# A change to a kernel

A Trainium2 kernel in Tile. Each change is traced through the code before it is run; then its result is given, and at the end why.

## The inputs

From the reference program:

~~~python
D_MODEL = 1024
BATCH = 1
SEQ = 512
DEPTH = 2
N_MIXERS = 2
EPS = 1e-6
SSM_EXPAND = 2
SSM_D_INNER = SSM_EXPAND * D_MODEL
SSM_HEAD_DIM = 64
SSM_HEADS = SSM_D_INNER // SSM_HEAD_DIM
SSM_GROUPS = 8
SSM_HEADS_PER_GROUP = SSM_HEADS // SSM_GROUPS
SSM_STATE = 128
SSM_CONV = 4
SSM_CHUNK = 128
SSM_BC_DIM = SSM_GROUPS * SSM_STATE
SSM_CONV_DIM = SSM_D_INNER + 2 * SSM_BC_DIM
SSM_IN_DIM = SSM_D_INNER + SSM_CONV_DIM + SSM_HEADS
ATT_HEAD_DIM = 64
ATT_Q_HEADS = D_MODEL // ATT_HEAD_DIM
ATT_KV_HEADS = 4
ATT_GQA = ATT_Q_HEADS // ATT_KV_HEADS
ATT_WIDTH = ATT_Q_HEADS * ATT_HEAD_DIM
ATT_KV_WIDTH = ATT_KV_HEADS * ATT_HEAD_DIM
ATT_IN_DIM = 2 * ATT_WIDTH + 2 * ATT_KV_WIDTH
WINDOW = 128
ATT_BLOCK = 128
ROPE_THETA = 500000.0
ROPE_DIM = ATT_HEAD_DIM // 4
N_SSM_LAYERS = (DEPTH + 1) // 2
N_ATT_LAYERS = DEPTH // 2
CHUNK = 64
D_CONV = D_MODEL // 2
N_CONV_GROUPS = 4
CONV_WIDTH = 31
D_POOL = D_MODEL // 2
POOL_WINDOWS = (2, 4, 8, 16)
HG_HEADS = 8
HG_DV = HG_DK
def setup_inputs(seed=0):
    out = dict(first_inputs(seed))
    for name, value in second_inputs(seed + 1).items():
        if name != "x":
            out[name + "_2"] = value
    return out
def setup_inputs(seed=0):
    import zlib
    import numpy as np
    out = dict(_drawn_inputs(seed))
    spreads = {}
    factors = {'att_sinks': 6.453,
     'cp_dw_b_2': 8.0,
     'cp_ln_g_2': 3.464,
     'cp_ln_b_2': 8.0,
     'cp_pool_scale_2': 2.769,
     'hg_gn_g_2': 3.843}
    for name, (base, spread) in spreads.items():
        noise = np.random.default_rng([zlib.crc32(name.encode()), seed]).standard_normal(out[name].shape)
        drawn = base * np.exp(spread * noise) if base else spread * noise
        out[name] = __import__('jax').numpy.asarray(drawn.astype(out[name].dtype))
    for name, factor in factors.items():
        out[name] = (out[name] * factor).astype(out[name].dtype)
    return out
~~~

## The kernel

This version passes the check below. Parts that the changes do not touch are left out, as marked.

~~~python
from contextlib import ExitStack
import numpy as np
import concourse.bass as bass
import concourse.tile as tile
from concourse import mybir
from concourse.bass_utils import run_bass_kernel_spmd
F32 = mybir.dt.float32
F32R = mybir.dt.float32r
AF = mybir.ActivationFunctionType
ALU = mybir.AluOpType
AX = mybir.AxisListType
PSUM = bass.MemoryType.PSUM
P = 128
T = 512
NK = 8
NEG = -1.0e30
# ... lines 17 to 23 left out
    def tile(self, shape, dtype, tag, name):
        banks = self.share[tag]
        b = banks[self.turn[tag] % len(banks)]
        self.turn[tag] += 1
        return self.pool.tile(shape, dtype, tag=f"bank{b}", name=name)
# ... lines 29 to 34 left out
        self.cx = cx
# ... lines 36 to 49 left out
        self.cx.nc.sync.dma_start(out=t[:, :n], in_=ap)
# ... lines 51 to 85 left out
def mmk(cx, out, w, nk, xs, k0=0, first=True, last=True, m=P, a=0, half=None):
# ... lines 87 to 92 left out
def outer(cx, outs, ws, xs, half=None):
# ... lines 94 to 97 left out
def split_scaled(cx, hi, lo, x, g):
    nc = cx.nc
    nc.scalar.activation(out=hi, in_=x, func=AF.Copy, scale=g)
# ... lines 101 to 115 left out
def xpair(cx, k):
    hi = cx.cp.tile([P, T], F32R, tag=f"xh{k}", name=f"xh{k}")
    lo = cx.cp.tile([P, T], F32R, tag=f"xl{k}", name=f"xl{k}")
    return hi, lo
class Norm:
    def __init__(self, cx, n, dim, add, apart=True, quick=False):
        self.cx, self.n, self.dim, self.eng, self.apart, self.quick = cx, n, dim, add, apart, quick
# ... lines 123 to 128 left out
        cx, nc = self.cx, self.cx.nc
# ... lines 130 to 143 left out
    def columns(self, x, at, c0, n):
        for c in range(c0, c0 + n):
            self.cx.nc.tensor.matmul(
                out=self.ps[:, at + c : at + c + 1], lhsT=x[:, c * P : (c + 1) * P],
                rhs=self.cx.ones[:, 0:1], start=True, stop=True,
            )
    def begin(self, half=None, tag="mm"):
        cx = self.cx
        c0, n = (0, 4) if half is None else (2 * half, 2)
        self.ps = cx.ps.tile([P, T], F32, tag=tag, name="ss")
# ... lines 154 to 159 left out
        cx, nc = self.cx, self.cx.nc
# ... lines 161 to 168 left out
    def spread(self, half=None, tag="mm"):
        cx = self.cx
        c0, n = (0, 4) if half is None else (2 * half, 2)
        ps2 = cx.ps.tile([P, T], F32, tag=tag, name="rsb")
        for c in range(n):
            cx.nc.tensor.matmul(
                out=ps2[:, c * P : (c + 1) * P], lhsT=self.r[:, c0 + c : c0 + c + 1].to_broadcast([P, P]),
                rhs=cx.ident, start=True, stop=True,
# ... lines 177 to 182 left out
class Normed:
    def __init__(self, cx, gain):
        self.cx, self.gain = cx, gain
        self.xs = [xpair(cx, k) for k in range(NK)]
        self.rs = cx.cp.tile([P, T], F32, tag="rs", name="rs")
        self.norm = Norm(cx, NK, 1024, cx.nc.vector, apart=False)
    def split(self, k, t=slice(0, T)):
        hi, lo = self.xs[k]
        split_scaled(self.cx, hi[:, t], lo[:, t], self.cx.X[k][:, t], self.gain(k))
    def split_all(self):
        for k in range(NK):
            self.split(k)
    def squares(self):
        for k in range(NK):
            self.norm.add(self.cx.X[k])
    def factors(self, tag="mm"):
        self.norm.begin(tag=tag)
        self.norm.sums()
        self.rcol = self.norm.r
    def spread(self, tag="mm"):
        self.cx.nc.scalar.copy(self.rs, self.norm.spread(tag=tag))
def mamba(cx):
    nc, sp = cx.nc, cx.sp
    with ExitStack() as es:
        lp, ps = cx.layer(es, "l0", mm=(0, 1, 2), tr=(3, 4), cb=(5,), seg=(6,), yd=(7,))
        nm = Normed(cx, lambda k: cx.v("pre_norm", k))
        xs, rs = nm.xs, nm.rs
        nm.split_all()
        H2 = 64
        (w,) = cx.w.next()
        ww = list(cx.w.next())
        pd = ps.tile([P, T], F32, tag="mm", name="pd")
        px = ps.tile([P, T], F32, tag="mm", name="pu")
        for k in range(NK):
            mmk(cx, pd[:H2], w, 1, xs, k, k == 0, k == NK - 1, m=H2, a=k)
            mmk(cx, px, ww[0], 1, xs, k, k == 0, k == NK - 1, a=k)
        ww = list(cx.w.next())
        nm.squares()
        nm.factors("tr")
        px1 = ps.tile([P, T], F32, tag="cb", name="pu")
        mmk(cx, px1, ww.pop(0), NK, xs)
        nm.spread("tr")
        def small(tag):
            where = {"sa": "z0", "sb": "z0", "sc": "z1", "sd": "z1", "dt": "hs", "acs": "hs"}[tag]
            return lp.tile([H2, T], F32, tag=where, name=tag, bufs=2)
        x_ = small("sa")
        nc.vector.tensor_tensor(out=x_, in0=pd[:H2], in1=rs[:H2], op=ALU.mult)
        nc.vector.tensor_scalar(
            out=x_, in0=x_, scalar1=cx.v("dt_bias", 0, H2), scalar2=None, op0=ALU.add
        )
        ab = small("sb")
        nc.vector.scalar_tensor_tensor(out=ab, in0=x_, scalar=-1.0, in1=x_, op0=ALU.mult, op1=ALU.min)
        e = small("sc")
        nc.scalar.activation(out=e, in_=ab, func=AF.Exp)
        den = small("sd")
        nc.vector.tensor_scalar(out=den, in0=e, scalar1=2.0, scalar2=None, op0=ALU.add)
        nc.vector.reciprocal(out=den, in_=den)
        nc.vector.tensor_tensor(out=e, in0=e, in1=den, op=ALU.mult)
        z2 = small("sb")
        nc.vector.tensor_tensor(out=z2, in0=e, in1=e, op=ALU.mult)
        pl = small("sd")
        nc.vector.tensor_scalar(out=pl, in0=z2, scalar1=1.0 / 15, scalar2=None, op0=ALU.mult)
        for c in (13, 11, 9, 7, 5, 3, 1):
            nc.vector.scalar_tensor_tensor(
                out=pl, in0=pl, scalar=1.0 / c, in1=z2 if c > 1 else e, op0=ALU.add, op1=ALU.mult
            )
        nc.vector.tensor_scalar(out=x_, in0=x_, scalar1=0.0, scalar2=None, op0=ALU.max)
        dt = small("dt")
        nc.vector.scalar_tensor_tensor(out=dt, in0=pl, scalar=2.0, in1=x_, op0=ALU.mult, op1=ALU.add)
        ea = sp.tile([H2, 1], F32, tag="ea", name="ea")
        nc.scalar.activation(out=ea, in_=cx.v("a_log", 0, H2), func=AF.Exp)
        a = small("sc")
        nc.vector.tensor_scalar(
            out=a, in0=dt, scalar1=ea[:, 0:1], scalar2=-1.0, op0=ALU.mult, op1=ALU.mult
        )
        acs = small("acs")
        for c in range(4):
            s = slice(c * P, (c + 1) * P)
            nc.vector.tensor_tensor_scan(
                out=acs[:, s], data0=cx.ones[:H2, :], data1=a[:, s], initial=0.0,
                op0=ALU.mult, op1=ALU.add,
            )
        R = lp.tile([72, T], F32R, tag="R", name="R")
        hi64 = lp.tile([H2, T], F32R, tag="z0", name="hi64", bufs=2)
        nc.scalar.copy(hi64, acs)
        nc.scalar.copy(R[0:32], acs[0:32])
        nc.vector.tensor_tensor(
# ... lines 270 to 275 stand in the diff
            out=N[32:64], in0=hi64[32:64].bitcast(F32), in1=acs[32:64], op=ALU.subtract
        )
        scr = cx.dp.tile([8, 32, P], F32, tag="scr", name="scr")
        for r in range(2):
            nc.sync.dma_start(
                out=scr[4 * r : 4 * r + 4].rearrange("c h s -> h c s"),
                in_=N[32 * r : 32 * r + 32].bitcast(F32).rearrange("h (c s) -> h c s", c=4),
            )
        dteT = small("sc")
        for c in range(3):
            s = slice(c * P, (c + 1) * P)
            nc.scalar.activation(
                out=dteT[:32, s], in_=acs[:32, s], func=AF.Exp, scale=-1.0,
                bias=acs[:32, c * P + P - 1 : c * P + P],
            )
        cdT = sp.tile([32, 2], F32, tag="cdT", name="cdT")
        cdd = sp.tile([32, 2, 32], F32, tag="cdd", name="cdd")
        for i in range(2):
            e0 = (i + 1) * P + P - 1
            nc.scalar.activation(out=cdT[:, i : i + 1], in_=acs[:32, e0 : e0 + 1], func=AF.Exp)
            nc.vector.tensor_scalar(
                out=cdd[:, i, :], in0=cx.ident[:32, :32], scalar1=cdT[:, i : i + 1], scalar2=None, op0=ALU.mult
            )
        tok = lp.tile([P, 288], F32, tag="tok", name="tok")
        dtk = tok[:, 0:128].rearrange("p (c h) -> p c h", c=4)
        dek = tok[:, 128:224].rearrange("p (c h) -> p c h", c=3)
        cdk = tok[:, 224:288].rearrange("p (c h) -> p c h", c=2)
        def token_rows():
            pt = ps.tile([P, T], F32, tag="tr", name="pt")
            for c in range(4):
                nc.tensor.transpose(pt[:, 32 * c : 32 * c + 32], dt[:32, c * P : (c + 1) * P], cx.ident[:32, :32])
            for c in range(3):
                nc.tensor.transpose(
                    pt[:, P + 32 * c : P + 32 * c + 32], dteT[:32, c * P : (c + 1) * P], cx.ident[:32, :32]
                )
            nc.tensor.matmul(out=pt[:, 224:288], lhsT=cx.ones[:32, :], rhs=cdd, start=True, stop=True)
            nc.scalar.copy(tok, pt[:, :288])
        cw = lp.tile([P, 160], F32, tag="cw", name="cw")
        at = cx.at["conv_w"]
        nc.vector.tensor_scalar(out=cw, in0=cx.vt[:, at : at + 160], scalar1=0.5, scalar2=None, op0=ALU.mult)
        Y = [None] * 16
        ny = Norm(cx, 16, 2048, nc.gpsimd)
        G = [dict() for _ in range(8)]
        def conv(g, which, w, vt):
            if w is None:
                pu = (px, px1)[vt]
            else:
                pu = ps.tile([P, T], F32, tag="mm", name="pu")
                mmk(cx, pu, w, NK, xs)
            u = lp.tile([P, T], F32, tag="u", name="u", bufs=2)
            nc.vector.tensor_tensor(out=u, in0=pu, in1=rs, op=ALU.mult)
            o = lp.tile([P, T], F32, tag=which, name=which, bufs=2)
            nc.scalar.activation(
                out=o, in_=u, func=AF.Identity, scale=cw[:, 4 * vt + 3 : 4 * vt + 4], bias=cw[:, 128 + vt : 129 + vt]
            )
            for j in (2, 1, 0):
                d = 3 - j
                nc.vector.scalar_tensor_tensor(
                    out=o[:, d:], in0=u[:, : T - d], scalar=cw[:, 4 * vt + j : 4 * vt + j + 1], in1=o[:, d:],
                    op0=ALU.mult, op1=ALU.add,
                )
            silu(cx, nc.vector, o, u)
            G[g][which] = o
        def gate(g, i, w):
            pu = ps.tile([P, T], F32, tag="mm", name="pu")
            mmk(cx, pu, w, NK, xs)
            o = lp.tile([P, T], F32, tag=f"z{i}", name=f"z{i}", bufs=2)
            nc.vector.scalar_tensor_tensor(out=o, in0=pu, scalar=0.5, in1=rs, op0=ALU.mult, op1=ALU.mult)
            u = lp.tile([P, T], F32, tag="u", name="th", bufs=2)
            silu(cx, nc.vector, o, u)
            G[g][f"z{i}"] = o
        def inputs(g, i, w):
            if i < 2:
                conv(g, f"x{i}", w, 2 * g + i)
            elif i == 2:
                conv(g, "B", w, 16 + g)
            elif i == 3:
                conv(g, "C", w, 24 + g)
            else:
                gate(g, i - 4, w)
        def tokens(g, i):
            d = G[g]
            p_ = ps.tile([P, T], F32, tag="tr", name="tr")
            for c in range(4):
                s = slice(c * P, (c + 1) * P)
                nc.tensor.transpose(p_[:, s], d[f"x{i}"][:, s], cx.ident)
            h0 = 4 * g + 2 * i
            if i == 0:
                d["xdt"] = lp.tile([P, 4, 4, 64], F32, tag="xdt", name="xdt", bufs=2)
                d["xde"] = lp.tile([P, 3, 4, 64], F32, tag="xde", name="xde", bufs=1)
            h = slice(2 * i, 2 * i + 2)
            nc.vector.tensor_tensor(
                out=d["xdt"][:, :, h, :],
                in0=p_.rearrange("p (c h q) -> p c h q", c=4, h=2),
                in1=dtk[:, :, h0 : h0 + 2, None].to_broadcast([P, 4, 2, 64]),
                op=ALU.mult,
            )
            nc.gpsimd.tensor_tensor(
                out=d["xde"][:, :, h, :],
                in0=d["xdt"][:, 0:3, h, :],
                in1=dek[:, :, h0 : h0 + 2, None].to_broadcast([P, 3, 2, 64]),
                op=ALU.mult,
            )
        def scores(g):
            d = G[g]
            p_ = ps.tile([P, T], F32, tag="cb", name="cb")
# ... lines 382 to 391 stand in the diff
            for c in range(3):
                s = slice(c * P, (c + 1) * P)
                nc.tensor.transpose(p_[:, s], d["B"][:, s], cx.ident)
            d["bt"] = lp.tile([P, 384], F32, tag="bt", name="bt", bufs=1)
            nc.scalar.copy(d["bt"], p_[:, :384])
        def states(g):
            d = G[g]
            hs = lp.tile([P, 3, 256], F32, tag="hs", name="hs", bufs=2)
            d["hs"] = hs
            for c in range(3):
                p_ = ps.tile([P, T], F32, tag="tr", name="st")
                nc.tensor.matmul(
                    out=p_[:, :256], lhsT=d["bt"][:, c * P : (c + 1) * P], rhs=d["xde"][:, c],
                    start=True, stop=True,
                )
                if c == 0:
                    nc.scalar.copy(hs[:, 0], p_[:, :256])
                else:
                    nc.gpsimd.tensor_tensor(
                        out=hs[:, c].rearrange("p (h q) -> p h q", h=4),
                        in0=hs[:, c - 1].rearrange("p (h q) -> p h q", h=4),
                        in1=cdk[:, c - 1, 4 * g : 4 * g + 4, None].to_broadcast([P, 4, 64]),
                        op=ALU.mult,
                    )
                    nc.vector.tensor_tensor(out=hs[:, c], in0=hs[:, c], in1=p_[:, :256], op=ALU.add)
# ... lines 417 to 448 stand in the diff
            for c in range(3):
                s = slice(c * P, (c + 1) * P)
                nc.tensor.matmul(
                    out=po[:, s], lhsT=d["hs"][:, c, 64 * h0 : 64 * h0 + 128],
                    rhs=d["C"][:, (c + 1) * P : (c + 2) * P], start=True, stop=True,
                )
            nc.vector.tensor_tensor(out=eb, in0=eb, in1=po[:, :384], op=ALU.mult)
            y = lp.tile([P, T], F32, tag="y", name=f"y{t}", bufs=17)
            nc.vector.scalar_tensor_tensor(
                out=y, in0=d[f"x{i}"], scalar=cx.v("ssm_d", t), in1=d["yd"], op0=ALU.mult, op1=ALU.add
            )
            nc.gpsimd.tensor_tensor(out=y[:, P:], in0=y[:, P:], in1=eb, op=ALU.add)
            nc.vector.tensor_tensor(out=y, in0=y, in1=d[f"z{i}"], op=ALU.mult)
            ny.add(y)
            Y[t] = y
        ys = []
        def gained(n):
            for t in range(len(ys), n):
                tag = ("xh" if t < 8 else "xl") + str(t % 8)
                hi = cx.cp.tile([P, T], F32R, tag=tag, name=f"yh{t}")
                lo = lp.tile([P, T], F32R, tag="y", name=f"yl{t}", bufs=17)
                split_scaled(cx, hi, lo, Y[t], cx.v("gate_norm", t))
                ys.append((hi, lo))
        out = []
        def early(i):
            if i % 2 == 0:
                w = cx.w.next()
                p_ = ps.tile([P, T], F32, tag="mm", name="po")
                out.append((p_, w))
                mmk(cx, p_, w[0], 8, ys, 0, True, False)
            else:
                p_, w = out[-1]
                mmk(cx, p_, w[1], 6, ys, 8, False, False)
        for g in range(9):
            for i in range(6):
                if g == 0 and i < 2:
                    inputs(0, i, None)
                elif g < 8:
                    if not ww:
                        ww = list(cx.w.next())
                    inputs(g, i, ww.pop(0))
                elif i < 4:
                    if i == 0:
                        gained(14)
                    early(i)
                if g > 0:
                    q = g - 1
                    if i == 0:
                        if q == 0:
                            token_rows()
                        scores(q)
                        tokens(q, 0)
                    elif i == 1:
                        tokens(q, 1)
                        btok(q)
                        decays(q, 0)
# ... lines 505 to 520 stand in the diff
            mmk(cx, p_, w[1], 2, ys, 14, False, True, a=6)
        rsy = lp.tile([P, T], F32, tag="z0", name="rsy", bufs=2)
        nc.scalar.copy(rsy, ny.finish(tag="tr"))
        held = {}
        def product(m, half=None):
            if m < 2:
                return out[m][0]
            if m not in held:
                held[m] = cx.w.next()
            n = T if half is None else T // 2
            p_ = ps.tile([P, n], F32, tag="mm", name="po")
            for i, w in enumerate(held[m]):
                mmk(cx, p_, w, 8, ys, 8 * i, i == 0, i == 1, half=half)
            return p_
        return post_norm(cx, lp, 0, product, rsy, ["x0", "x0", "x1", "x1", "B", "B", "C", "C"], {}, ("cb", "tr"))
def post_norm(cx, lp, layer, product, rsy, tags, bufs, psum, whole=6):
    nc = cx.nc
    norm = Norm(cx, NK, 1024, nc.vector, quick=True)
    out = [
        lp.tile([P, T], F32, tag=tags[m], name=f"o{m}", bufs=bufs.get(tags[m], 2)) for m in range(NK)
    ]
    def take(m, half=None):
        p_ = product(m, half)
        t = slice(0, T) if half is None else slice(256 * half, 256 * half + 256)
        if rsy is not None:
            nc.vector.tensor_tensor(out=out[m][:, t], in0=p_, in1=rsy[:, t], op=ALU.mult)
        else:
            nc.vector.tensor_copy(out[m][:, t], p_)
        norm.add(out[m][:, t] if rsy is not None or m == NK - 1 else p_, t, m == NK - 1)
    for m in range(whole):
        take(m)
    name, col = (("pre_norm", 8), ("norm_mix", 0))[layer]
    nm = Normed(cx, lambda k: cx.v(name, col + k))
    def update(half, r):
        t = slice(256 * half, 256 * half + 256)
        for m in range(NK):
            o, x = out[m][:, t], cx.X[m][:, t]
            nc.vector.scalar_tensor_tensor(
                out=o, in0=o, scalar=cx.v("post_norm", 8 * layer + m), in1=r[:, :256], op0=ALU.mult, op1=ALU.mult
            )
            nc.vector.tensor_tensor(out=x, in0=x, in1=o, op=ALU.add)
            if m % 2:
                hi, lo = (y[:, t] for y in nm.xs[m])
                nc.scalar.activation(out=hi, in_=x, func=AF.Copy, scale=nm.gain(m))
                nc.scalar.activation(out=o, in_=x, func=AF.Copy, scale=nm.gain(m))
                nc.gpsimd.tensor_tensor(out=lo, in0=o, in1=hi.bitcast(F32), op=ALU.subtract)
            else:
                nm.split(m, t)
    rr = []
    for half in range(2):
        for m in range(whole, NK):
            take(m, half)
        norm.begin(half, tag=psum[0])
        norm.sums(half)
        rr.append(norm.spread(half, tag=psum[1]))
    for half in range(2):
        update(half, rr[half])
    return nm
def rope_tables(cx, lp, pi):
    nc = cx.nc
    TWO_PI_INV = 0.15915494309189535
    MAGIC = 12582912.0
    C1, C2, C3 = 6.28125, 1.93500518798828125e-3, 3.01992452e-7
    cosT = lp.tile([P, T], F32, tag="cosT", name="cosT")
    sinT = lp.tile([P, T], F32, tag="sinT", name="sinT")
    ang = lp.tile([P, T], F32, tag="qr", name="ang", bufs=2)
    nc.vector.tensor_copy(ang, pi)
    nc.vector.tensor_scalar(out=ang, in0=ang, scalar1=cx.v("inv", 0), scalar2=None, op0=ALU.mult)
    k = cosT
    nc.vector.tensor_scalar(out=k, in0=ang, scalar1=TWO_PI_INV, scalar2=MAGIC, op0=ALU.mult, op1=ALU.add)
    nc.vector.tensor_scalar(out=k, in0=k, scalar1=MAGIC, scalar2=None, op0=ALU.subtract)
    for c in (C1, C2, C3):
        nc.vector.scalar_tensor_tensor(out=ang, in0=k, scalar=-c, in1=ang, op0=ALU.mult, op1=ALU.add)
    nc.vector.tensor_scalar(
        out=ang, in0=ang, scalar1=3.1415925, scalar2=-3.1415925, op0=ALU.min, op1=ALU.max
    )
    nc.scalar.activation(out=sinT, in_=ang, func=AF.Sin)
    nc.vector.tensor_scalar(out=sinT, in0=sinT, scalar1=cx.v("sgn", 0), scalar2=None, op0=ALU.mult)
    nc.scalar.activation(out=cosT, in_=ang, func=AF.Sin, scale=0.5)
    nc.vector.tensor_tensor(out=cosT, in0=cosT, in1=cosT, op=ALU.mult)
    nc.vector.tensor_scalar(out=cosT, in0=cosT, scalar1=-2.0, scalar2=1.0, op0=ALU.mult, op1=ALU.add)
    return cosT, sinT
def attention(cx, nm):
    nc, sp = cx.nc, cx.sp
    with ExitStack() as es:
        lp, ps = cx.layer(es, "l1", mm=(6, 7, 1), po=(2,), tr=(3, 4), sc=(0, 5))
        cx.amask = lp.tile([P, 2, 256], F32, tag="amask", name="amask")
        pi = lp.tile([P, T], mybir.dt.int32, tag="qr", name="pi", bufs=2)
        nc.gpsimd.dma_start(out=pi, in_=cx.I["positions"].to_broadcast([P, T]))
        nc.gpsimd.dma_start(out=cx.amask, in_=cx.I["amask"])
# ... lines 611 to 613 left out
        first.append(ps.tile([P, T], F32, tag="po", name="pq"))
# ... lines 615 to 622 left out
        def value(half):
            pv = ps.tile([P, T], F32, tag="sc", name="pv")
            for b in range(2):
# ... lines 626 to 634 left out
                nc.scalar.activation(
                    out=V[:, c], in_=pv[:, 256 * b : 256 * b + 256], func=AF.Copy, scale=rcol[:, c : c + 1]
# ... lines 637 to 654 left out
        for j in range(2):
            kr = rope(first[j])
            for r in (0, 64):
# ... lines 658 to 660 left out
                nc.vector.tensor_scalar(
                    out=kh[:, :P], in0=cx.ident, scalar1=0.0, scalar2=None, op0=ALU.mult
# ... lines 663 to 696 left out
        def score(t, n):
# ... lines 698 to 703 left out
            for i in range(2):
# ... lines 705 to 709 left out
                nc.vector.tensor_tensor_reduce(
                    out=pt[:, i], in0=p_[:, i], in1=cx.amask[:, 0 if n == 0 else 1], scale=0.125,
# ... lines 712 to 715 left out
        def softmax(t):
# ... lines 717 to 720 left out
            for n in range(4):
                for i in range(2):
                    c = 2 * n + i
                    nc.scalar.activation(
                        out=d["p"][n][:, i], in_=d["p"][n][:, i], func=AF.Exp, bias=nm[:, c : c + 1],
# ... lines 726 to 729 left out
            nc.vector.tensor_tensor(
                out=es_.rearrange("p (n i) -> p n i", i=2), in0=nm.rearrange("p (n i) -> p n i", i=2),
                in1=sk[:, None, :].to_broadcast([P, 4, 2]), op=ALU.add,
            )
            nc.scalar.activation(out=es_, in_=es_, func=AF.Exp)
# ... lines 735 to 737 left out
        def values(t):
            d = D[t]
            po = ps.tile([P, T], F32, tag="po", name="po")
            for n in range(4):
# ... lines 742 to 750 left out
                for i in range(2):
                    for b in range(b0, 2):
                        nc.tensor.transpose(tr[:, b, i], pt[:, i, b * P : (b + 1) * P], cx.ident)
# ... lines 754 to 794 left out
def residual(cx, m, p_, t=slice(0, T)):
    x = cx.X[m][:, t]
    cx.nc.vector.tensor_tensor(out=x, in0=p_, in1=x, op=ALU.add)
def ffn(cx, layer, banks, out=None):
    nc = cx.nc
    with ExitStack() as es:
        lp, ps = cx.layer(es, f"ffn{layer}", mm=banks)
# ... lines 802 to 846 left out
def conv_pool(cx, nm):
    nc, sp = cx.nc, cx.sp
    with ExitStack() as es:
        lp, ps = cx.layer(es, "l2", mm=(2, 0, 5, 7, 1), conv=(3, 4), ln=(6,))
# ... lines 851 to 873 left out
        def conv(i):
# ... lines 875 to 877 left out
            for j in range(TAPS_POOL):
                tap = cx.v("dw_w", 31 * i + j)
                t = g if j == 0 else lp.tile([P, T], F32, tag="ct", name="ct", bufs=8)
                if j < TAPS_ACT:
                    nc.scalar.activation(out=t, in_=av[:, j : j + T], func=AF.Copy, scale=tap)
                else:
                    nc.gpsimd.tensor_tensor(out=t, in0=av[:, j : j + T], in1=tap.to_broadcast([P, T]), op=ALU.mult)
# ... lines 885 to 899 left out
        def conv_pe(i):
            d = D[i]
            pc = ps.tile([P, T], F32, tag="conv", name="pc")
            for j in range(31 - TAPS_PE, 31):
# ... lines 904 to 906 left out
                nc.scalar.activation(out=dh, in_=cx.ident, func=AF.Copy, scale=th[:, c])
                nc.scalar.activation(out=dl, in_=cx.ident, func=AF.Copy, scale=tl[:, c])
# ... lines 909 to 991 left out
        for i in range(4):
            nc.tensor.matmul(out=pm, lhsT=cx.ones, rhs=A[i], start=i == 0, stop=i == 3)
# ... lines 994 to 1013 left out
def hgrn(cx):
    nc, sp = cx.nc, cx.sp
    U8 = mybir.dt.uint8
    with ExitStack() as es:
        lp, ps = cx.layer(es, "l3", mm=(0, 1, 2), G=(3, 4), tr=(5, 6), po=(7,))
# ... lines 1019 to 1034 left out
        nc.gpsimd.dma_start(out=lv, in_=cx.I["lvl"])
        nc.vector.tensor_copy(
            msk.rearrange("p l (c t) -> p l c t", c=4), lv[:, :, None, :].to_broadcast([P, 8, 4, 64])
        )
        onesr = lp.tile([P, P], F32R, tag="onesr", name="onesr")
        nc.vector.tensor_copy(onesr, cx.ones)
# ... lines 1041 to 1053 left out
        nc.scalar.activation(out=e0, in_=e0, func=AF.Exp)
        nc.scalar.activation(out=lb, in_=lb, func=AF.Exp)
# ... lines 1056 to 1110 left out
        def value(j, ww):
            V = lp.tile([P, 4, 256], F32, tag="V", name="V", bufs=2)
            for half in range(2):
                pv = ps.tile([P, T], F32, tag="mm", name="pv")
                for i in range(2):
# ... lines 1116 to 1124 left out
                    nc.scalar.activation(
                        out=V[:, c], in_=pv[:, 256 * i : 256 * i + 256], func=AF.Copy, scale=rcol[:, c : c + 1]
# ... lines 1127 to 1129 left out
        def grow(h, i):
# ... lines 1131 to 1144 left out
            by = bass.AP(b.tensor, b.offset, [b.ap[0], [1, 2], [2, n], [0, hs]])
            nc.vector.tensor_tensor(out=ap(new, hs, T - hs), in0=ap(z, hs, T - hs), in1=by, op=ALU.mult)
# ... lines 1147 to 1154 left out
        def even(h):
# ... lines 1156 to 1163 left out
            nc.tensor.matmul(out=p_.rearrange("p c t -> p (c t)"), lhsT=cx.ones, rhs=qk, start=True, stop=True)
# ... lines 1165 to 1190 left out
        def states(h):
# ... lines 1192 to 1195 left out
            for c in range(3):
                s = slice(c * P, (c + 1) * P)
                nc.tensor.transpose(p_[:, s], z[:, 1, s], cx.ident)
# ... lines 1199 to 1212 left out
        def output(h):
# ... lines 1214 to 1232 left out
            nc.scalar.activation(out=sq, in_=p2, func=AF.Ln, scale=1.0 / P, bias=cx.eps[:, 0:1])
            nc.scalar.activation(out=sq, in_=sq, func=AF.Exp, scale=-0.5)
# ... lines 1235 to 1267 left out
            drain(4)
            value(j, cx.w.next())
            for h in (2 * j, 2 * j + 1):
                work.append(lambda h=h: states(h))
                work.append(lambda h=h: output(h))
            drain(7)
        for j in range(4):
            ww = cx.w.next() if j > 1 else (None, None)
            for i in range(2):
                forget(2 * j + i, ww[i])
        gates(0)
        gates(1)
        for h in range(4):
            silu(h)
        with log_set():
            heads(0)
            heads(1)
            drain(2)
            gates(2)
            drain(2)
        for h in (4, 5):
            silu(h)
        with log_set():
            heads(2)
            heads(3)
            drain(2)
            gates(3)
        for h in (6, 7):
            silu(h)
        with log_set():
            drain(len(work))
        ww = []
        for m in range(NK):
            if m % 2 == 0:
                ww = cx.w.next()
            p_ = ps.tile([P, T], F32, tag="G" if m in (3, 4) else "mm", name="po")
            mmk(cx, p_, ww[m % 2], NK, OS)
            residual(cx, m, p_)
def final_norm(cx, down, out):
    nc = cx.nc
    norm = Norm(cx, NK, 1024, nc.vector, quick=True)
    for k in range(NK - 1):
        norm.add(cx.X[k])
    w = [cx.w.next(), cx.w.next()]
    for k in range(NK - 1):
        nc.scalar.activation(out=cx.X[k], in_=cx.X[k], func=AF.Copy, scale=cx.v("final", k))
    r = cx.cp.tile([P, T], F32, tag="rs", name="rn")
    last = cx.X[NK - 1]
    for half in range(2):
        t = slice(256 * half, 256 * half + 256)
        norm.begin(half)
        residual(cx, NK - 1, down(w, half), t)
        y = cx.wp.tile([P, NK, 256], F32, tag="raw", name="y", bufs=2)
        norm.add(last[:, t], t, True)
        norm.sums(half)
        nc.scalar.activation(out=last[:, t], in_=last[:, t], func=AF.Copy, scale=cx.v("final", NK - 1))
        r_ = norm.spread(half)
        nc.scalar.copy(r[:, t], r_[:, :256])
        for k in range(NK):
            pool = k in (0, 2, 4)
            eng = nc.gpsimd if pool else nc.vector
            eng.tensor_tensor(out=y[:, k], in0=cx.X[k][:, t], in1=r[:, t] if pool else r_[:, :256], op=ALU.mult)
        n = (8, 2)[half]
        for k in range(0, NK, n):
            nc.sync.dma_start(
                out=out[k : k + n, :, t].rearrange("k p t -> p k t"), in_=y[:, k : k + n]
            )
class Vectors:
    def __init__(self):
        self.at, self.cols, self.n = {}, [], 0
    def add(self, name, a):
        self.at[name] = self.n
        self.cols.append(a)
        self.n += a.shape[1]
def columns(v):
    return np.ascontiguousarray(v).reshape(-1, P).T
def tiles_k(w):
    k, m = w.shape
    return w.reshape(k // P, P, m // P, P).transpose(2, 1, 0, 3).reshape(m // P, P, k)
def constants():
# ... lines 1348 to 1362 stand in the diff
    amask = np.where(np.stack([first, band], axis=1), f(0), f(NEG)).astype(f)
    lvl = np.zeros((P, 8, 64), f)
    same = lambda n: i[:, None] // n == i[None] // n
    lvl[:, 0] = same(1)[:, 0::2]
    lvl[:, 1] = same(2)[:, 1::2]
    for n in range(1, 7):
        late = i >> n & 1 == 1
        lvl[:, n + 1] = (same(2 << n) & ~late[:, None])[:, late]
# ... lines 1371 to 1379 stand in the diff
def pack(inp):
    a = {k: np.asarray(v) for k, v in inp.items()}
    d = dict(constants())
    vec = Vectors()
    d["xT"] = a["x"][0].T.reshape(NK, P, T)
    vec.add("pre_norm", columns(a["pre_norm"]))
    vec.add("post_norm", columns(a["post_norm"]))
    w = a["ssm_w_in"][0]
    zz, xx, bb, cc, dd = np.split(w, [2048, 4096, 5120, 6144], axis=1)
    order = []
    for g in range(8):
        s2, s1 = slice(256 * g, 256 * g + 256), slice(P * g, P * g + P)
        order += [xx[:, s2], bb[:, s1], cc[:, s1], zz[:, s2]]
    d["w0dt"] = np.concatenate([dd, dd], axis=1).reshape(NK, P, 64).transpose(1, 0, 2).reshape(P, T)
    d["w0in"] = pairs(tiles_k(np.concatenate(order, axis=1)))
    d["w0out"] = tiles_k(a["ssm_w_out"][0])
    cw = a["ssm_conv_w"][0].reshape(4, 32, P)
    vec.add("conv_w", cw.transpose(2, 1, 0).reshape(P, P))
    vec.add("conv_b", columns(a["ssm_conv_b"][0]))
    rows = lambda v: np.concatenate([v, v, v, v]).reshape(P, 1)
    vec.add("dt_bias", rows(a["ssm_dt_bias"][0]))
    vec.add("a_log", rows(a["ssm_a_log"][0]))
    vec.add("ssm_d", np.repeat(a["ssm_d"][0], 64).reshape(16, P).T)
    vec.add("gate_norm", columns(a["ssm_gate_norm"][0]))
    w = a["att_w_in"][0]
    qq, kk, vv, gg = np.split(w, [1024, 1280, 1536], axis=1)
    heads = [(t + 4 * (t // 4), t + 4 * (t // 4) + 4) for t in range(8)]
    perm = np.concatenate([np.arange(64 * h, 64 * h + 64) for p in heads for h in p])
    qt, gt = tiles_k(qq[:, perm]), tiles_k(gg[:, perm])
    qg = [qt[0], gt[0], qt[1]]
    for t in range(1, 8):
        qg += [qt[t + 1], gt[t]] if t < 7 else [gt[7]]
    qg = np.stack(qg)
    d["w1kv"] = np.stack(
        [pairs(tiles_k(kk))[0], vv.reshape(NK, P, 256).transpose(1, 0, 2).reshape(P, 2048)]
    )
    d["w1qg"] = pairs(qg)
    d["w1out"] = pairs(tiles_k(a["att_w_out"][0][perm]))
    d["positions"] = a["positions"]
    vec.add("sinks", np.broadcast_to(a["att_sinks"][0][[h for p in heads for h in p]], (P, 16)))
    inv = np.zeros((P, 1), np.float32)
    sgn = np.zeros((P, 1), np.float32)
    for r in range(P):
        if r % 64 < 16:
            inv[r] = 500000.0 ** (-(r % 8) / 8.0)
            sgn[r] = -1 if r % 64 < 8 else 1
    vec.add("inv", inv)
    vec.add("sgn", sgn)
    vec.add("norm_mix", columns(a["norm_mix_g_2"]))
    vec.add("norm_ffn", columns(a["norm_ffn_g_2"]))
    vec.add("final", columns(a["final_g_2"]))
    w = tiles_k(a["cp_w_in_2"][0])
    d["w2in"] = pairs(np.concatenate([np.stack([w[0:4], w[4:8]], axis=1).reshape(8, P, 1024), w[8:12]]))
    d["w2pool"] = a["cp_pool_w_2"][0].transpose(1, 0, 2).reshape(P, T)
    w = a["cp_w_out_2"][0]
    quads = lambda t: t.reshape(2, 4, P, T).transpose(0, 2, 1, 3).reshape(2, P, 2048)
    d["w2out"] = np.concatenate([quads(tiles_k(w[512:])), quads(tiles_k(w[:512]))])
    vec.add("dw_w", a["cp_dw_w_2"][0].reshape(31, 4, P).transpose(2, 1, 0).reshape(P, 124))
    for n in ("dw_b", "ln_g", "ln_b", "pool_scale"):
        vec.add(n, columns(a[f"cp_{n}_2"][0]))
    cnt = np.ones((P, 4, 16), np.float32)
    for g in range(4):
        n = 2 << g
        cnt[:, g, :n] = n / np.arange(1.0, n + 1)
    vec.add("cnt", cnt.reshape(P, 64))
    w = a["hg_w_in_2"][0]
    qq, ff, vv, gg = np.split(w, 4, axis=1)
    qq, ff, gg = (pairs(tiles_k(x)) for x in (qq, ff, gg))
    vv = vv.reshape(NK, P, 4, 256).transpose(2, 1, 0, 3).reshape(4, P, 2048)
    d["w3in"] = np.stack(
        [*ff, gg[0], gg[1], qq[0], vv[0], qq[1], vv[1], gg[2], qq[2], vv[2], qq[3], vv[3], gg[3]]
    )
    d["w3out"] = pairs(tiles_k(a["hg_w_out_2"][0]))
    vec.add("lb", columns(a["hg_lb_logits_2"]))
    vec.add("gn_g", columns(a["hg_gn_g_2"][0]))
    for i in range(2):
        d[f"wf{i}"] = np.stack([tiles_k(a["ffn_w3_2"][i]), tiles_k(a["ffn_w1_2"][i])], axis=2).reshape(22, P, 2048)
        w = tiles_k(a["ffn_w2_2"][i])
        d[f"wg{i}"] = w.reshape(8, P, 2, 1408).transpose(0, 2, 1, 3).reshape(16, P, 1408)
    d["vec"] = np.concatenate(vec.cols, axis=1)
    d = {k: np.ascontiguousarray(v) for k, v in d.items()}
    return d, vec
def build(tc, I, O, vec, layers=(0, 1, 2, 3)):
    cx = Ctx()
    cx.tc, cx.nc, cx.I = tc, tc.nc, I
    nc = tc.nc
    with ExitStack() as es:
        pool = lambda **k: es.enter_context(tc.tile_pool(**k))
        cx.cp = pool(name="cp", bufs=1)
        cx.wp = pool(name="wp", bufs=1)
        cx.tp = pool(name="tp", bufs=2)
        cx.sp = pool(name="sp", bufs=2)
        cx.ps = Banks(pool(name="ps", bufs=1, space=PSUM))
        cx.dp = pool(name="dp", bufs=1, space=bass.MemoryType.DRAM)
        cp = cx.cp
        cx.mhalf = cp.tile([P, 4], F32, tag="mhalf", name="mhalf")
        nc.vector.memset(cx.mhalf, -0.5)
        cx.first = cp.tile([P, 4], F32, tag="first", name="first")
        nc.scalar.square(cx.first, cx.mhalf)
# ... lines 1479 to 1487 stand in the diff
        cx.vt, cx.at = vt, vec.at
        cx.w = Weights(cx)
        if 0 in layers:
            cx.w.add(I["w0dt"], 512)
            for i in range(2):
                cx.w.add(I["w0in"][0][:, 1024 * i : 1024 * i + 1024], 1024)
            for i in range(1, 24):
                cx.w.add(I["w0in"][i], 2048, i in (2, 3))
            for i in range(8):
                cx.w.add(I["w0out"][i], 2048)
        if 1 in layers:
            for i, ap in enumerate((I["w1kv"][0], I["w1qg"][0], I["w1kv"][1], *(I["w1qg"][i] for i in range(1, 8)))):
                cx.w.add(ap, 2048, i in (0, 2))
            for i in range(4):
                cx.w.add(I["w1out"][i], 2048, i < 2)
        def add_ffn(l):
            for i in range(22):
                cx.w.add(I[f"wf{l}"][i], 2048)
            for i in range(16):
                cx.w.add(I[f"wg{l}"][i], 1408)
        if 2 in layers:
            for i in range(6):
                cx.w.add(I["w2in"][i], 2048, i == 1)
            cx.w.add(I["w2pool"], 512)
            for i in range(4):
                cx.w.add(I["w2out"][i], 2048, i == 1)
            add_ffn(0)
        if 3 in layers:
            for i in range(16):
                cx.w.add(I["w3in"][i], 2048)
            for i in range(4):
                cx.w.add(I["w3out"][i], 2048)
            add_ffn(1)
        cx.X = []
        for k in range(NK):
            t = cp.tile([P, T], F32, tag=f"x{k}", name=f"x{k}")
            if k == 0:
                cx.w._dma()
            nc.sync.dma_start(out=t, in_=I["xT"][k])
            cx.X.append(t)
            if k == 1:
# ... lines 1529 to 1536 stand in the diff
            return n
        nm = None
        if 0 in layers:
            nm = mamba(cx)
        if 1 in layers:
            nm = attention(cx, nm or entry("pre_norm", 8))
        if 2 in layers:
            conv_pool(cx, nm or entry("norm_mix", 0))
            ffn(cx, 0, (3, 4, 6, 2, 0, 5, 7, 1))
        if 3 in layers:
            hgrn(cx)
            ffn(cx, 1, (3, 4, 5, 6, 7, 0, 1, 2), O["out"])
        else:
            for k in range(NK):
                nc.sync.dma_start(out=O["out"][k], in_=cx.X[k])
def kernel(**inputs):
    import concourse.bacc as bacc
    arrays, vec = pack(inputs)
    nc = bacc.Bacc("TRN2", target_bir_lowering=False, num_devices=1)
    ins = {
        k: nc.dram_tensor(k, v.shape, mybir.dt.from_np(v.dtype), kind="ExternalInput").ap()
        for k, v in arrays.items()
    }
    outs = {"out": nc.dram_tensor("out", (NK, P, T), F32, kind="ExternalOutput").ap()}
    with tile.TileContext(nc) as tc:
        build(tc, ins, outs, vec)
    r = run_bass_kernel_spmd(nc, [arrays], core_ids=[0])
    return np.ascontiguousarray(r.results[0]["out"].reshape(NK * P, T).T)[None]
~~~

## The check

Each version is built for the chip and then run in the instruction-level simulator with its race detector on. The run must end, and the outputs must be finite and agree with the reference within bounds. A version can fail by a data race, a semaphore race, a deadlock, NaN or inf, wrong values, a read of memory that it has not written, or a refusal by the build. The simulator fills memory that was never written with NaN and refuses most reads of bytes that still belong to an earlier tile. Tile gives a tile its slot at its first write; tiles of one tag take their slots in the order in which the code first writes them, while other ready work may be reordered; a deadlock over slots is found when the kernel is built. The race detector takes semaphore waits and drains, with what follows from them, as order. Queue order serves between TensorE's matmuls and transposes, except in the row-tile case below; on another engine it does not order a compute instruction's write after an earlier compute instruction's read, whatever the distance. It also counts as data races, when nothing orders them, two engines on one PSUM bank and 32-partition quadrant, reads included; two matmuls from different row tiles of one tiling mode into one bank and quadrant; and two Pool instructions in which different Q7 cores both read or both write the same 16 partitions, the cores being counted from each operand's start partition. A wait on an engine's compute instruction covers its earlier compute instructions. Most reads of SBUF or PSUM bytes last written under another tensor's name are refused, padding included.

## Change 1, to the kernel above

~~~diff
--- before.py
+++ after.py
@@ -270,6 +270,8 @@
             out=R[32:64], in0=acs[32:64], in1=hi64[32:64].bitcast(F32), op=ALU.subtract
         )
         nc.gpsimd.dma_start(out=R[64:72], in_=cx.I["selc"])
+        selp = lp.tile([72, 32], F32, tag="selp", name="selp")
+        nc.gpsimd.dma_start(out=selp, in_=cx.I["selp"])
         N = lp.tile([H2, T], F32R, tag="z0", name="N", bufs=2)
         nc.scalar.activation(out=N[0:32], in_=acs[0:32], func=AF.Copy, scale=-1.0)
         nc.vector.tensor_tensor(
@@ -382,10 +384,18 @@
             for c in range(4):
                 s = slice(c * P, (c + 1) * P)
                 nc.tensor.matmul(out=p_[:, s], lhsT=d["B"][:, s], rhs=d["C"][:, s], start=True, stop=True)
+            by = lambda t: t.rearrange("p (c l) -> p c l", c=4)
+            nc.vector.tensor_tensor(
+                out=by(p_), in0=by(p_), in1=cx.keep[:, None, :].to_broadcast([P, 4, P]), op=ALU.mult
+            )
             d["cb"] = p_
             d["lt"] = lp.tile([72, 6, P], F32R, tag="lt", name="lt", bufs=2)
-            nc.gpsimd.dma_start(out=d["lt"][0:64], in_=cx.I["selh"][:, g])
+            nc.gpsimd.dma_start(out=d["lt"][0:64, 0:4], in_=cx.I["selh"][:, g])
             nc.gpsimd.dma_start(out=d["lt"][64:72, 0:4], in_=scr[:, 4 * g : 4 * g + 4])
+            nc.gpsimd.tensor_copy(
+                d["lt"][:, 4:6].rearrange("r i (h q) -> r (i h) q", h=2),
+                selp[:, 4 * g : 4 * g + 4, None].to_broadcast([72, 4, 64]),
+            )
         def btok(g):
             d = G[g]
             p_ = ps.tile([P, T], F32, tag="tr", name="tr")
@@ -417,32 +427,29 @@
         def decays(g, h):
             d = G[g]
             p_ = ps.tile([P, T], F32, tag="seg", name="seg")
-            nc.tensor.matmul(out=p_, lhsT=d["lt"][:, h], rhs=R, start=True, stop=False)
-            nc.tensor.matmul(
-                out=p_, lhsT=cx.identr, rhs=cx.negm[:, None, :].to_broadcast([P, 4, P]), start=False, stop=True
-            )
+            nc.tensor.matmul(out=p_, lhsT=d["lt"][:, h], rhs=R, start=True, stop=True)
             m = lp.tile([P, T], F32, tag="dec", name="dec", bufs=3)
-            nc.scalar.activation(out=m, in_=p_, func=AF.Exp)
+            nc.scalar.activation(out=m, in_=p_, func=AF.Relu, scale=-1.0)
+            nc.scalar.activation(out=m, in_=m, func=AF.Exp, scale=-1.0)
             nc.vector.tensor_tensor(out=m, in0=m, in1=d["cb"], op=ALU.mult)
             d[h] = m
-        def diagonal(g, h):
+        def diagonal(g, i):
             d = G[g]
-            if h % 2 == 0:
-                d["yd"] = ps.tile([P, T], F32, tag="yd", name="yd")
-            r0 = 64 * (h % 2)
+            d["yd"] = ps.tile([P, T], F32, tag="yd", name="yd")
             for c in range(4):
                 s = slice(c * P, (c + 1) * P)
-                nc.tensor.matmul(
-                    out=d["yd"][r0 : r0 + 64, s], lhsT=d["xdt"][:, c, h], rhs=d[h][:, s], start=True, stop=True
-                )
+                for r in range(2):
+                    h = 2 * i + r
+                    nc.tensor.matmul(
+                        out=d["yd"][64 * r : 64 * r + 64, s], lhsT=d["xdt"][:, c, h], rhs=d[h][:, s],
+                        start=True, stop=True,
+                    )
         def finish(g, i):
             d = G[g]
             t = 2 * g + i
             pe = ps.tile([P, T], F32, tag="tr", name="eb")
             h0 = 2 * i
-            nc.tensor.matmul(
-                out=pe, lhsT=d["lt"][0:64, 4 + i], rhs=R[0:64], start=True, stop=True
-            )
+            nc.tensor.matmul(out=pe, lhsT=d["lt"][:, 4 + i], rhs=R, start=True, stop=True)
             eb = lp.tile([P, 384], F32, tag="eb", name="eb", bufs=1)
             nc.scalar.activation(out=eb, in_=pe[:, P:], func=AF.Exp)
             po = ps.tile([P, T], F32, tag="tr", name="yo")
@@ -505,16 +512,14 @@
                     elif i == 2:
                         decays(q, 1)
                         states(q)
-                        diagonal(q, 0)
                     elif i == 3:
                         decays(q, 2)
-                        diagonal(q, 1)
+                        diagonal(q, 0)
                         finish(q, 0)
                     elif i == 4:
                         decays(q, 3)
-                        diagonal(q, 2)
                     else:
-                        diagonal(q, 3)
+                        diagonal(q, 1)
                         finish(q, 1)
         gained(16)
         for p_, w in out:
@@ -1348,15 +1353,16 @@
     f = np.float32
     ident = np.eye(P, dtype=f)
     i = np.arange(P)
-    negm = np.where(i[:, None] > i[None, :], f(NEG), f(0)).astype(f)
+    keep = np.where(i[:, None] > i[None, :], f(0), f(1)).astype(f)
     selc = np.zeros((8, 4, P), f)
     for c in range(4):
         selc[c, c] = selc[4 + c, c] = 1
-    selh = np.zeros((64, 8, 6, P), f)
+    selh = np.zeros((64, 8, 4, P), f)
+    selp = np.zeros((72, 32), f)
     for h in range(32):
         for r in (h, 32 + h):
             selh[r, h // 4, h % 4] = 1
-            selh[r, h // 4, 4 + h % 4 // 2, 64 * (h % 2) : 64 * (h % 2) + 64] = 1
+            selp[r, h] = 1
     j = np.arange(256)
     band = (j[None] > i[:, None]) & (j[None] <= i[:, None] + P)
     first = band & (j[None] >= P)
@@ -1371,9 +1377,10 @@
     return {
         "amask": amask,
         "lvl": lvl,
-        "cst": np.concatenate([ident, np.ones((P, P), f), negm], axis=1),
+        "cst": np.concatenate([ident, np.ones((P, P), f), keep], axis=1),
         "selc": selc.reshape(8, T),
         "selh": selh,
+        "selp": selp,
     }
 def pairs(t):
     return t.reshape(t.shape[0] // 2, 2, P, t.shape[2]).transpose(0, 2, 1, 3).reshape(t.shape[0] // 2, P, -1)
@@ -1479,9 +1486,7 @@
         vt = cp.tile([P, vec.n], F32, tag="vec", name="vec")
         nc.scalar.dma_start(out=vt, in_=I["vec"])
         cst = cp.tile([P, 384], F32, tag="cst", name="cst")
-        cx.ident, cx.ones = cst[:, 0:P], cst[:, P : 2 * P]
-        cr = cp.tile([P, 256], F32R, tag="cr", name="cr")
-        cx.identr, cx.negm = cr[:, :P], cr[:, P:]
+        cx.ident, cx.ones, cx.keep = cst[:, 0:P], cst[:, P : 2 * P], cst[:, 2 * P :]
         cx.eps = cp.tile([P, 1], F32, tag="eps", name="eps")
         nc.vector.memset(cx.eps, 1e-6)
         cx.v = lambda name, k, rows=P: vt[:rows, vec.at[name] + k : vec.at[name] + k + 1]
@@ -1529,8 +1534,6 @@
                 cx.w._dma()
             if k == 2:
                 nc.sync.dma_start(out=cst, in_=I["cst"])
-                nc.vector.tensor_copy(cr[:, :P], cst[:, 0:P])
-                nc.vector.tensor_copy(cr[:, P:], cst[:, 256:384])
         def entry(name, col):
             n = Normed(cx, lambda k: cx.v(name, col + k))
             n.split_all()
~~~

### Trace

1. The hunks in order.
 - `selp`: new SBUF tile [72, 32] F32 in `lp`, loaded by a gpsimd DMA from a new input.
 - `scores`: a VectorE multiply in place on the `cb` bank (5). The `selh` DMA is cut to `lt[0:64, 0:4]`, and a Pool copy fills `lt[:, 4:6]`.
 - `decays`: the mask matmul is dropped, so the `seg` bank (6) gets one matmul. Exp becomes Relu then Exp in the `dec` tile.
 - `diagonal`: now once per pair of heads, on the `yd` bank (7), eight matmuls with the halves interleaved. `finish`: contraction grows from 64 to 72 rows.
 - Schedule: diagonals move to i = 3 and i = 5.
 - `constants`: `keep` replaces `negm`, `selh` becomes (64, 8, 4, P), `selp` is new.
 - `build`: `cr` and its two copies go, and `cx.keep` is a view of `cst`.

2. `selp` source. `constants()` returns `"selp"` of shape (72, 32), `pack` starts from `dict(constants())`, and `kernel` makes a DRAM tensor for each array. The DMA is F32 to F32 with equal shapes and writes all 72 rows, so no row of the tile stays NaN. Only one tile of this tag is made, so no later tile takes its slot. SBUF: a small tile is added and `cr`, 1024 bytes per partition, is removed; no space sum is needed.

3. `lt[:, 4:6]`. The slice is [72, 2, 128] with steps 128 and 1. Splitting 128 into (h=2, q=64) gives steps 128, 64, 1, and (i h) merges into four steps of 64. Source: `selp[:, 4 * g : 4 * g + 4, None]` broadcast to [72, 4, 64]. For g = 0, block i = 1, h = 1 takes column 3; for g = 7 the columns are 28 to 31, the last of 32. The old table put head h at slot `4 + h % 4 // 2`, half `h % 2`; head 4g+2i+r lands in the same place. Pool reads and writes SBUF only, and the values 0 and 1 convert to F32R exactly.

4. Are all bytes of `lt` written before a read? Rows 0–63, slots 0–3 come from `selh[:, g]`, now [64, 4, 128], matching `lt[0:64, 0:4]`. Rows 64–71, slots 0–3 come from `scr`. Rows 0–71, slots 4–5 come from the Pool copy. Previously rows 64–71 of slots 4–5 were unwritten and the matmul stopped at row 64; now it reads 72 rows. `selp` sets rows h and 32 + h only, at most 63, so rows 64–71 are zeros. `R[64:72]` holds `selc`, finite, so its contribution is zero. The sum in `pe` is still hi + lo of the cumulative sum.

5. Order and Pool cores on `lt`. The tile has bufs=2, so group g reuses the slot of g − 2. The last reader there is the `pe` matmul of `finish(g-2, 1)`, written earlier in the code; Tile tracks it for the DMA and the copy alike. The writers of one group touch disjoint bytes: 64–71 differ in slots, 0–63 differ in slots. Could two Q7 cores meet on one group of 16 partitions? The copy's operands start at partition 0, as do the printed Pool compute operations of this layer (`xde`, `hs`, `y`, and `lo` in `post_norm`), so the same core serves the same partitions in each. This closes.

6. The mask in PSUM. `out=by(p_), in0=by(p_), in1=cx.keep[...]`: one tensor input is in PSUM, the other in SBUF, output F32. The Trainium skill's page on PSUM allows VectorE 4-byte writes and at most one PSUM tensor input, and both rules hold. The matmuls are complete first through Tile's dependency, and bank 5 is next touched by VectorE in `decays`, then by PE for the next group after `decays(q, 3)`. Bank 5 is not shared with another tag in this layer. Each product has start=True and stop=True, so nothing accumulates onto the VectorE data.

7. Who writes `cx.keep`? The view is `cst[:, 2 * P :]`, 128 columns of a [P, 384] tile. The DMA at k == 2 loads ident, ones, keep in that order, before `mamba` is traced. Other uses of `cx.identr` or `cx.negm` would fail; the printed lines have none left, and the omitted lines cannot be judged.

8. Arithmetic of `decays`. The matmul gives p[s, l] = acs[l] − acs[s] within a chunk. `a` is −dt·exp(a_log), negative, so for l ≥ s p is at most zero apart from rounding. Relu with scale −1 gives −p there, and Exp with scale −1 gives exp(p): the old value. For l < s p is positive, Relu gives 0 and Exp gives 1, so overflow cannot occur; the factor is then multiplied by a `cb` that is 0 there. `keep` is 0 where `i[:, None] > i[None, :]`, row s above column l, exactly where NEG stood. Infinity times zero was the danger, and the Relu removes it. On the diagonal p is near 0, clipped to at most 0, within rounding.

9. ScalarE neighbours. The Exp reads `m` just written by Relu on the same engine. Tile generates the needed wait on that RAW edge. The `seg` bank is now released after the Relu; the next `decays` matmul waits for that. The Trainium skill's ScalarE page says cheap functions such as relu appear in every table set, so the function is legal beside Exp.

10. `dec` slots, bufs=3. For q = 0: heads 0, 1, 2 take s0, s1, s2. At i = 3 `decays(q, 2)` precedes `diagonal(q, 0)` and needs a third slot while heads 0 and 1 live. Is it free? For q = 0 it is; head 3 then takes s0, whose reader `diagonal(q, 0)` is earlier in the code. For q = 1: head 0 takes s1 (freed by `diagonal(0, 0)`), head 1 takes s2 and head 2 takes s0, both freed by `diagonal(0, 1)` at i = 5. For q = 7 the same rotation holds, the last diagonal being at g = 8, i = 5. Every awaited reader precedes the waiting writer, so no cycle arises.

11. `yd`, bank 7. `diagonal(q, 0)` makes it at i = 3 and `finish(q, 0)` reads it at i = 3, before `diagonal(q, 1)` replaces `d["yd"]` at i = 5. `diagonal(q, 1)` reads heads 2 and 3 through `h = 2 * i + r`, and `finish(q, 1)` follows. All 128 rows × 512 columns are written: c = 0..3, r = 0, 1, 64 rows each. `xdt` is complete after `tokens(q, 1)` at i = 1.

12. Interleaved halves in one bank. All eight matmuls contract 128 rows, so the row tile is the same, and the outputs start at 0 and 64: different column tiles on disjoint partitions. The Trainium skill's page on PSUM permits column tiles in one bank at once and warns only of row tiles. A start=True on quadrants 2–3 clears bits only there; each product is single-shot, so cleared bits lose nothing.

13. `finish` with 72 rows. lhsT and rhs both start at partition 0 with 72 rows, the same shape as in `decays`. Its `tr` rotation is unchanged: `pe` then `po`, and `states` still takes three tiles before.

14. Weighing. No fault was met. The riskiest new access is the 72-row read of `lt[:, 4 + i]`, closed by the Pool copy over all rows from a fully loaded `selp`; second is the unmasked exponent, closed by `func=AF.Relu, scale=-1.0`. What remains is an omitted use of the removed `cx.identr` or `cx.negm`. The forecast is that the version passes.

Verdict before the run: it passes the check (chance of passing: 90 in 100).

### Result

The version passed the check. It also gave the right result on a Trainium2 chip.

## Why change 1 passed

A near version produced NaN or inf:

~~~text
NonfiniteError: dt.float32@seg_627_set:[[512, 128], [1, 512]]_acted has 207 nonfinite elements, 0.31585693359375%
~~~

From that version to this one:

~~~diff
--- before.py
+++ after.py
@@ -430,6 +430,7 @@
             nc.tensor.matmul(out=p_, lhsT=d["lt"][:, h], rhs=R, start=True, stop=True)
             m = lp.tile([P, T], F32, tag="dec", name="dec", bufs=3)
-            nc.scalar.activation(out=m, in_=p_, func=AF.Exp)
-            nc.vector.scalar_tensor_tensor(out=m, in0=m, scalar=1.0, in1=d["cb"], op0=ALU.min, op1=ALU.mult)
+            nc.scalar.activation(out=m, in_=p_, func=AF.Relu, scale=-1.0)
+            nc.scalar.activation(out=m, in_=m, func=AF.Exp, scale=-1.0)
+            nc.vector.tensor_tensor(out=m, in0=m, in1=d["cb"], op=ALU.mult)
             d[h] = m
         def diagonal(g, i):
~~~

The risky place is the exponent once the NEG matmul is gone. In `decays` p is the cumulative sum at column l minus that at row s. The sums fall along a chunk, so for l < s p is positive and can be large.

`nc.scalar.activation(out=m, in_=p_, func=AF.Relu, scale=-1.0)` keeps max(-p, 0). Exp with `scale=-1.0` then gives exp(p) for l ≥ s and 1 for the rest, and `cx.keep`, already multiplied into the `cb` bank, removes the rest.

The near version ran a plain Exp on `p_` and capped afterwards with `op0=ALU.min`. Its message names the activation result read from a `seg` tile, with 207 nonfinite elements, 0.31585693359375% of 128 × 512. The check stops at the infinite Exp output, before the min with 1.0 could count. The rule comes from the stated check, which fails a version by NaN or inf, and from the message, which names an intermediate result and not an output. That the 207 elements lie where l < s is likely; the message gives no positions. The near version on a chip: not run. The old kernel was safe because `cx.negm` entered the sum before Exp.

The trace in hindsight. Step 8 decided it: "Relu gives 0 and Exp gives 1, so overflow cannot occur". One sentence there is too narrow: "Infinity times zero was the danger". The near version caps with min 1.0 before the product, so no infinity meets a zero there, and it still fails: the infinite Exp output alone is refused. Steps 7 and 14 left open a use of `cx.identr` or `cx.negm` in left-out lines; the pass rules out any that the build reaches. The `dec` rotation of step 10 recounts correctly: tiles 4, 5 and 6 take s1, s2 and s0, and tile 28 takes s1 again.

To carry over. When an additive mask before an exponent becomes a multiplicative one after it, check that the exponent's argument is bounded before the Exp for the masked elements too; a cap after the Exp comes too late for this check.
